# Sharing the closing RMS norm between VectorE and GpSimd, with the last square moved to VectorE and filler matmuls on TensorE

A Trainium2 kernel in raw Bass, reviewed for correctness before it was run.

## The reference

~~~python
import jax, jax.numpy as jnp
from jax import lax
import numpy as np
D_MODEL = 1024
BATCH = 1
SEQ = 512
DEPTH = 1
CHUNK = 64
EPS = 1e-6
ROPE_THETA = 10000.0
NEG_INF = -1e30
ATT_HEADS = 8
ATT_KV_HEADS = 2
ATT_HEAD_DIM = D_MODEL // ATT_HEADS
WINDOW = 128
WINDOW_CHUNKS = WINDOW // CHUNK
RET_HEADS = D_MODEL // 256
RET_QK_DIM = 256
RET_V_DIM = 512
PEER_HEADS = 8
N_KEYS = 128
N_EXPERTS = N_KEYS * N_KEYS
PEER_QUERY_DIM = 256
PEER_TOPK = 16
PEER_TOKEN_BLOCK = 128
PLE_DIM = 256
ATT_Q_W = ATT_HEADS * ATT_HEAD_DIM
ATT_KV_W = ATT_KV_HEADS * ATT_HEAD_DIM
RET_QK_W = RET_HEADS * RET_QK_DIM
RET_V_W = RET_HEADS * RET_V_DIM
IN_SPLITS = (ATT_Q_W, ATT_KV_W, ATT_KV_W, RET_QK_W, RET_QK_W, RET_V_W, RET_V_W, D_MODEL, D_MODEL)
IN_W = sum(IN_SPLITS)
kernel_name = "hybrid_swa_retention_peer_block"
def rms_norm(x, g):
    xf = x.astype(jnp.float32)
    y = xf * lax.rsqrt(jnp.mean(xf * xf, axis=-1, keepdims=True) + EPS)
    return (y * g.astype(jnp.float32)).astype(x.dtype)
def rope_tables(seq, dim):
    inv = 1.0 / (ROPE_THETA ** (jnp.arange(0, dim, 2, dtype=jnp.float32) / dim))
    ang = jnp.arange(seq, dtype=jnp.float32)[:, None] * inv[None, :]
    return jnp.cos(ang), jnp.sin(ang)
def apply_rope(t, cos, sin):
    t1, t2 = jnp.split(t.astype(jnp.float32), 2, axis=-1)
    c = cos[None, :, None, :]
    s = sin[None, :, None, :]
    return jnp.concatenate([t1 * c - t2 * s, t1 * s + t2 * c], axis=-1).astype(t.dtype)
def sliding_window_gqa(q, k, v, sinks):
    B, S, Hq, Dh = q.shape
    Hkv = k.shape[2]
    G = Hq // Hkv
    nc = S // CHUNK
    qc = q.reshape(B, nc, CHUNK, Hkv, G, Dh)
    def band(t):
        tc = t.reshape(B, nc, CHUNK, Hkv, Dh)
        shifted = [jnp.pad(tc, ((0, 0), (j, 0), (0, 0), (0, 0), (0, 0)))[:, :nc]
                   for j in range(WINDOW_CHUNKS - 1, -1, -1)]
        return jnp.concatenate(shifted, axis=2)
    kb, vb = band(k), band(v)
    scores = jnp.einsum('bcqhgd,bckhd->bchgqk', qc, kb,
                        preferred_element_type=jnp.float32) * (Dh ** -0.5)
    chunk_id = jnp.arange(nc)[:, None]
    key_offset = (WINDOW_CHUNKS - 1) - jnp.arange(WINDOW_CHUNKS * CHUNK)[None, :] // CHUNK
    valid = chunk_id >= key_offset
    scores = jnp.where(valid[None, :, None, None, None, :], scores, NEG_INF)
    sink = jnp.broadcast_to(sinks.astype(jnp.float32).reshape(1, 1, Hkv, G, 1, 1),
                            scores.shape[:-1] + (1,))
    probs = jax.nn.softmax(jnp.concatenate([scores, sink], axis=-1), axis=-1)[..., :-1]
    out = jnp.einsum('bchgqk,bckhd->bcqhgd', probs.astype(v.dtype), vb)
    return out.reshape(B, S, Hq * Dh)
def retention(q, k, v):
    B, S, H, dk = q.shape
    dv = v.shape[-1]
    nc = S // CHUNK
    log_gamma = jnp.log(1.0 - 2.0 ** (-5.0 - jnp.arange(H, dtype=jnp.float32)))
    pos = jnp.arange(CHUNK, dtype=jnp.float32)
    diff = pos[:, None] - pos[None, :]
    decay = jnp.where(diff >= 0,
                      jnp.exp(log_gamma[:, None, None] * jnp.maximum(diff, 0.0)[None]), 0.0)
    qf = q.astype(jnp.float32).reshape(B, nc, CHUNK, H, dk)
    kf = k.astype(jnp.float32).reshape(B, nc, CHUNK, H, dk) * (dk ** -0.5)
    vf = v.astype(jnp.float32).reshape(B, nc, CHUNK, H, dv)
    inner = jnp.einsum('bcnhd,bcmhd->bchnm', qf, kf) * decay[None, None]
    y_inner = jnp.einsum('bchnm,bcmhe->bcnhe', inner, vf)
    k_decay = jnp.exp(log_gamma[None, :] * (CHUNK - 1.0 - pos)[:, None])
    q_decay = jnp.exp(log_gamma[None, :] * (pos + 1.0)[:, None])
    chunk_decay = jnp.exp(log_gamma * CHUNK)
    def step(state, inp):
        qc, kc, vc = inp
        y = jnp.einsum('bnhd,bhde->bnhe', qc * q_decay[None, :, :, None], state)
        state = state * chunk_decay[None, :, None, None] + jnp.einsum(
            'bmhd,bmhe->bhde', kc * k_decay[None, :, :, None], vc)
        return state, y
    init = jnp.zeros((B, H, dk, dv), jnp.float32)
    _, y_cross = lax.scan(step, init, (jnp.swapaxes(qf, 0, 1), jnp.swapaxes(kf, 0, 1),
                                       jnp.swapaxes(vf, 0, 1)))
    y = y_inner + jnp.swapaxes(y_cross, 0, 1)
    return y.reshape(B, S, H, dv)
def peer(h, w_query, sub_keys, expert_down, expert_up):
    B, S, D = h.shape
    half = PEER_QUERY_DIM // 2
    q = (h @ w_query).reshape(B, S, PEER_HEADS, 2, half).astype(jnp.float32)
    sk = sub_keys.astype(jnp.float32)
    s1 = jnp.einsum('bshd,kd->bshk', q[..., 0, :], sk[0])
    s2 = jnp.einsum('bshd,kd->bshk', q[..., 1, :], sk[1])
    v1, i1 = lax.top_k(s1, PEER_TOPK)
    v2, i2 = lax.top_k(s2, PEER_TOPK)
    cand = (v1[..., :, None] + v2[..., None, :]).reshape(B, S, PEER_HEADS, PEER_TOPK * PEER_TOPK)
    cand_idx = (i1[..., :, None] * N_KEYS + i2[..., None, :]).reshape(B, S, PEER_HEADS, PEER_TOPK * PEER_TOPK)
    top_s, top_pos = lax.top_k(cand, PEER_TOPK)
    expert_idx = jnp.take_along_axis(cand_idx, top_pos, axis=-1)
    gates = jax.nn.softmax(top_s, axis=-1)
    n_tok = B * S
    nb = n_tok // PEER_TOKEN_BLOCK
    hk = PEER_HEADS * PEER_TOPK
    hb = h.reshape(nb, PEER_TOKEN_BLOCK, D)
    ib = expert_idx.reshape(nb, PEER_TOKEN_BLOCK, hk)
    gb = gates.reshape(nb, PEER_TOKEN_BLOCK, hk)
    def block(args):
        hx, idx, g = args
        u = jnp.take(expert_down, idx, axis=0)
        act = jax.nn.gelu(jnp.einsum('td,ted->te', hx, u, preferred_element_type=jnp.float32))
        vv = jnp.take(expert_up, idx, axis=0)
        return jnp.einsum('te,ted->td', (act * g).astype(hx.dtype), vv)
    y = lax.map(block, (hb, ib, gb))
    return y.reshape(B, S, D)
def setup_inputs(seed: int = 0) -> dict:
    key = jax.random.key(seed)
    ks = jax.random.split(key, 20)
    f32 = jnp.float32
    nrm = lambda k, shape, scale: jax.random.normal(k, shape, f32) * scale
    gain = lambda k, shape: 1.0 + 0.02 * jax.random.normal(k, shape, f32)
    return {
        "x": nrm(ks[0], (BATCH, SEQ, D_MODEL), 1.0),
        "p": nrm(ks[1], (DEPTH, BATCH, SEQ, PLE_DIM), 1.0),
        "mix_norm": gain(ks[2], (DEPTH, D_MODEL)),
        "w_in": nrm(ks[3], (DEPTH, D_MODEL, IN_W), D_MODEL ** -0.5),
        "attn_sinks": nrm(ks[4], (DEPTH, ATT_HEADS), 1.0),
        "w_o_att": nrm(ks[5], (DEPTH, ATT_Q_W, D_MODEL), ATT_Q_W ** -0.5),
        "w_o_ret": nrm(ks[6], (DEPTH, RET_V_W, D_MODEL), RET_V_W ** -0.5),
        "w_out": nrm(ks[7], (DEPTH, D_MODEL, D_MODEL), D_MODEL ** -0.5),
        "ffn_norm": gain(ks[8], (DEPTH, D_MODEL)),
        "w_peer_query": nrm(ks[9], (DEPTH, D_MODEL, PEER_HEADS * PEER_QUERY_DIM), D_MODEL ** -0.5),
        "peer_sub_keys": nrm(ks[10], (DEPTH, 2, N_KEYS, PEER_QUERY_DIM // 2), (PEER_QUERY_DIM // 2) ** -0.5),
        "peer_down": nrm(ks[11], (DEPTH, N_EXPERTS, D_MODEL), D_MODEL ** -0.5),
        "peer_up": nrm(ks[12], (DEPTH, N_EXPERTS, D_MODEL), PEER_HEADS ** -0.5),
        "ple_norm": gain(ks[13], (DEPTH, D_MODEL)),
        "w_ple_gate": nrm(ks[14], (DEPTH, D_MODEL, D_MODEL), D_MODEL ** -0.5),
        "w_ple_proj": nrm(ks[15], (DEPTH, PLE_DIM, D_MODEL), PLE_DIM ** -0.5),
        "final_norm": gain(ks[16], (D_MODEL,)),
    }
def reference(x, p, mix_norm, w_in, attn_sinks, w_o_att, w_o_ret, w_out, ffn_norm,
              w_peer_query, peer_sub_keys, peer_down, peer_up, ple_norm, w_ple_gate,
              w_ple_proj, final_norm):
    B, S, D = x.shape
    cos_a, sin_a = rope_tables(S, ATT_HEAD_DIM)
    cos_r, sin_r = rope_tables(S, RET_QK_DIM)
    split_points = [int(v) for v in np.cumsum(IN_SPLITS)[:-1]]
    for i in range(DEPTH):
        h = rms_norm(x, mix_norm[i])
        z = h @ w_in[i]
        aq, ak, av, rq, rk, rv, rg, ga, gr = jnp.split(z, split_points, axis=-1)
        aq = apply_rope(aq.reshape(B, S, ATT_HEADS, ATT_HEAD_DIM), cos_a, sin_a)
        ak = apply_rope(ak.reshape(B, S, ATT_KV_HEADS, ATT_HEAD_DIM), cos_a, sin_a)
        av = av.reshape(B, S, ATT_KV_HEADS, ATT_HEAD_DIM)
        y_att = sliding_window_gqa(aq, ak, av, attn_sinks[i]) @ w_o_att[i]
        rq = apply_rope(rq.reshape(B, S, RET_HEADS, RET_QK_DIM), cos_r, sin_r)
        rk = apply_rope(rk.reshape(B, S, RET_HEADS, RET_QK_DIM), cos_r, sin_r)
        rv = rv.reshape(B, S, RET_HEADS, RET_V_DIM)
        yr = retention(rq, rk, rv)
        mu = jnp.mean(yr, axis=-1, keepdims=True)
        var = jnp.mean(jnp.square(yr - mu), axis=-1, keepdims=True)
        yr = (yr - mu) * lax.rsqrt(var + EPS)
        yr = jax.nn.silu(rg.reshape(B, S, RET_HEADS, RET_V_DIM).astype(jnp.float32)) * yr
        y_ret = yr.reshape(B, S, RET_V_W).astype(x.dtype) @ w_o_ret[i]
        merged = jax.nn.sigmoid(ga) * y_att + jax.nn.sigmoid(gr) * y_ret
        x = x + merged @ w_out[i]
        x = x + peer(rms_norm(x, ffn_norm[i]), w_peer_query[i], peer_sub_keys[i],
                     peer_down[i], peer_up[i])
        gate = jax.nn.sigmoid(rms_norm(x, ple_norm[i]) @ w_ple_gate[i])
        x = x + gate * (p[i] @ w_ple_proj[i])
    return rms_norm(x, final_norm)
_drawn_inputs = setup_inputs
def setup_inputs(seed=0):
    import zlib
    import numpy as np
    out = dict(_drawn_inputs(seed))
    spreads = {}
    factors = {'attn_sinks': 8.0, 'ple_norm': 38.508, 'final_norm': 8.173}
    for name, (base, spread) in spreads.items():
        noise = np.random.default_rng([zlib.crc32(name.encode()), seed]).standard_normal(out[name].shape)
        drawn = base * np.exp(spread * noise) if base else spread * noise
        out[name] = __import__('jax').numpy.asarray(drawn.astype(out[name].dtype))
    for name, factor in factors.items():
        out[name] = (out[name] * factor).astype(out[name].dtype)
    return out
~~~

## The kernel before

This version passed the check below.

Parts that the change does not touch are left out, as marked.

~~~python
from contextlib import ExitStack
import numpy as np
import concourse.bass as bass
from concourse import mybir
F32 = mybir.dt.float32
F32R = mybir.dt.float32r
U32 = mybir.dt.uint32
ALU = mybir.AluOpType
ACT = mybir.ActivationFunctionType
AX_X, AX_XY = mybir.AxisListType.X, mybir.AxisListType.XY
D, S, CHUNK, EPS = 1024, 512, 64, 1e-6
AH, AKV, ADH = 8, 2, 128
RH, RDK, RDV = 4, 256, 512
PH, NKEY, TOPK = 8, 128, 16
PLE = 256
NEG = -1e30
P = 128
KT = D // P
TT = S // P
LOWEST = -3.0e38
AQ0, AK0, AV0 = 0, AH * ADH, AH * ADH + AKV * ADH
RQ0 = AV0 + AKV * ADH
# ... lines 23 to 26 left out
UW = 1024
RAW = 4
RING = 8
FILLERS = [("gr", KT - 2), ("gr", KT - 1), ("ga", 0), ("ga", 1)]
# ... lines 31 to 52 left out
UNITS = weight_units()
NU = len(UNITS)
UNIT = {k: n for n, k in enumerate(UNITS)}
DN0, UP0 = UNIT[("dn", 0)], UNIT[("up", 0)]
LEAD = 5
# ... lines 58 to 77 left out
OUT = {k: n for n, k in enumerate(projection_outputs())}
ASIDE = (("rk", 0), ("rk", 1))
SLOT = {k: n for n, k in enumerate(k for k in OUT if k not in ASIDE)}
LAST_UNIT = {}
# ... lines 82 to 92 left out
USED_AT = {}
# ... lines 94 to 99 left out
        _units = [LAST_UNIT[_k]]
    for _u in _units:
        USED_AT[_u] = _n
S_AT = [sum(S - P * i for i in range(j)) for j in range(TT)]
SMALL = 3 * P + 4 * KT + AH + 2 * NKEY
SCRATCH = 15104
HALVES = (slice(0, S // 2), slice(S // 2, S))
TD = S - P
TDT = TD // P
NX = 32
TZ = TD - NX
TG = 32
NTG = TD // TG
JQ = 4
STEP = 8
FIRST_Z = 7
EXP_AT, SELECT_AT = 4, 6
AHEAD = 2
RAW_Q = 4
NPAIR = PH * TOPK
WIDE_ROWS, NARROW = 4, 4
NWIDE = WIDE_ROWS * TOPK
NCAND = NWIDE + (TOPK - WIDE_ROWS) * NARROW
U_SLOTS = 4
V_SLOTS = 6
PLAIN_HEADS = 4
DOTS_DECODE, DOTS_HEAD = 2, 13
DOTS_EXP, DOTS_SELECT = 5, 5
DOTS_EARLY = (PH - 1) * DOTS_DECODE + (PH - PLAIN_HEADS) * DOTS_HEAD + DOTS_EXP + DOTS_SELECT
DOT_QUADS = ((1, 3, 5, 7, 9, 10, 11, 13, 14, 15),
             (0, 1, 3, 4, 5, 6, 8, 9, 10, 11, 13, 14, 15),
             (0, 1, 2, 3, 4, 5, 6, 8, 9, 10, 11, 12, 15),
             (0, 1, 3, 4, 5, 6, 8, 9, 10, 11, 13, 14, 15),
             (0, 1, 3, 4, 5, 6, 8, 9, 10, 11, 13, 14, 15),
             (0, 1, 3, 4, 5, 6, 8, 9, 10, 11, 13, 14, 15))
NMAIN = DOTS_EARLY + 3
NROWS = NPAIR + NX
REP_AT, TOK_AT, EXTRA_TURN = (0, 2), (2, 6), 5
NGATE = sum(map(len, DOT_QUADS))
NLAST = NROWS - DOTS_EARLY - NGATE
AXPY_LAG = 8
FETCH_AT = (3, 3, 4, 4, 5, 6, 7, 7, 8, 8, 9, 9, 10, 10, 11, 11, 12, 13, 14, 16, 17, 19, 20, 21, 22,
# ... lines 142 to 148 left out
def row_of(s):
    if NMAIN <= s < NMAIN + NX:
        return True, s - NMAIN
    return False, s if s < NMAIN else s - NX
def up_unit_of(n):
    return 15 * n // 16
FETCH_DOWN, FETCH_UP, ADD_UP_AT = {}, {}, {}
# ... lines 156 to 160 left out
def block_program(nc, xT_d, w_d, small_d, rope_r_d, decay_d, rope_a_d, mask_d, pT_d, down_d, up_d, out_d):
    gate_d = nc.dram_tensor("gate_scratch", (NTG, P, NKEY * TG), F32, kind="Internal").ap()
    act_d = nc.dram_tensor("act_scratch", (NKEY // 2, P, 2 * TD), F32, kind="Internal").ap()
    x_d = nc.dram_tensor("x_scratch", (P, KT, S), F32, kind="Internal").ap()
    with ExitStack() as ctx:
        def sb(name, shape, dt=F32):
            return ctx.enter_context(nc.sbuf_tensor(name, shape, dt))
        def sem(name):
            return ctx.enter_context(nc.semaphore(name))
        xT = sb("xT", [P, KT, S])
        raw = sb("raw", [P, RAW, UW])
        w_hi = sb("w_hi", [P, RING, UW], F32R)
        w_lo = sb("w_lo", [P, RING, UW], F32R)
        h_hi = sb("h_hi", [P, KT, S], F32R)
        h_lo = sb("h_lo", [P, KT, S], F32R)
        b_hi = sb("b_hi", [P, KT, S], F32R)
# ... lines 177 to 258 left out
        bank = ctx.enter_context(nc.psum_tensor("bank", [P, 8, 512], F32))
# ... lines 260 to 276 left out
        u_hi_ready, u_ready = sem("u_hi_ready"), sem("u_ready")
        sq_ready, sq_used, ss_done = sem("sq_ready"), sem("sq_used"), sem("ss_done")
        ms_ready, rms_ready = sem("ms_ready"), sem("rms_ready")
        inv_ready, spread_done = sem("inv_ready"), sem("spread_done")
        normed_ready = sem("normed_ready")
        h_hi_ready, h_ready = sem("h_hi_ready"), sem("h_ready")
        x_ready = sem("x_ready")
        rot_ready = sem("rot_ready")
        rs_done, rs_ready = sem("rs_done"), sem("rs_ready")
# ... lines 286 to 302 left out
        x_spilled, x_back = sem("x_spilled"), sem("x_back")
        ident_ready = sem("ident_ready")
        extra_ready, extra_dotted, extra_gelu = sem("extra_ready"), sem("extra_dotted"), sem("extra_gelu")
        extra_gated = sem("extra_gated")
        filled, copies_ready = sem("filled"), sem("copies_ready")
        htok_done, expert_ready, dot_done = sem("htok_done"), sem("expert_ready"), sem("dot_done")
        u_landed = [sem(f"u_landed{i}") for i in range(U_SLOTS)]
        v_landed = [sem(f"v_landed{i}") for i in range(V_SLOTS)]
        keysT_ready, dots_gelu, act_sparse_ready = sem("keysT_ready"), sem("dots_gelu"), sem("act_sparse_ready")
        axpy_done, up_tile_done = sem("axpy_done"), sem("up_tile_done")
        y_act_ready, y_dve_ready, yT_done = sem("y_act_ready"), sem("y_dve_ready"), sem("yT_done")
        z_done, act_ready = sem("z_done"), sem("act_ready")
        act_written = [sem("act_written0"), sem("act_written1")]
        gate_landed = [sem(f"gate_landed{i}") for i in range(3)]
        acts_landed = [sem(f"acts_landed{i}") for i in range(3)]
        wgt_ready, wgt_hi_ready, wgt_split = sem("wgt_ready"), sem("wgt_hi_ready"), sem("wgt_split")
        up_done, up_added = sem("up_done"), sem("up_added")
        p_hi_ready, p_split, pproj_ready = sem("p_hi_ready"), sem("p_split"), sem("pproj_ready")
        scaled_ready = sem("scaled_ready")
        final_ready, stored = sem("final_ready"), sem("stored")
        dve_step = sem("dve_step")
        block = ctx.enter_context(nc.Block())
        w_rounds = w_d[0:NU // RAW * RAW].rearrange("(r s) p n -> s r p n", s=RAW)
        gate_quads = gate_d.rearrange("g p (i b n) -> b i p g n", b=2, n=JQ * TG)
        act_quads = act_d.rearrange("(i b a) p n -> b i p a n", b=2, a=2)
        gate_pairs = gate_d.rearrange("(i b) p n -> b i p n", b=2)
        act_pairs = act_d.rearrange("(i a) p n -> a i p n", a=STEP // 2)
        def scattered(q):
            return bank[:, 2 + q % 2, :].rearrange("p (t j) -> p t j", t=4)
        keys_T = keysT.rearrange("p n (i b c) -> p n i b c", i=NTG // 2, b=2)
        gates_T = bank[:, 6, 0:TD].rearrange("p (i b c) -> p i b c", i=NTG // 2, b=2)
        iota_p = bank[:, 6, TD:S]
        idx_p, ids_p = bank[:, 7, 0:P], bank[:, 7, P:P + TOPK]
        u1_p, wide_p = bank[:, 6, 0:P].bitcast(U32), bank[:, 6, P:2 * P]
        val_p = bank[:, 6, 2 * P:2 * P + TT * TOPK].rearrange("p (t k) -> p t k", t=TT)
        gsum_p, raw_gates = bank[:, 6, 0:TT * PH], bank[:, 7, :]
        row_col = bank[:, 7, 2 * P:S].rearrange("p (h t a k) -> p h t a k", h=2, t=TT, a=2)
        h_tok = bank[:, 4:6, :].rearrange("p b n -> p (b n)")
        y_sparse = bank[:, 4:6, :].rearrange("p b n -> p (b n)")
        UP_BANKS = ((6, 7), (2, 3), (0, 1))
        YT_BANKS = (6, 7, 2, 3, 4, 5, 6, 7)
# ... lines 344 to 347 left out
        def last_gate(x):
            return bank[:, 5 - 3 * x, HALVES[x]]
        def wait_output(eng, key):
            eng.wait_ge(proj_done, OUT[key] + 1)
# ... lines 352 to 358 left out
                eng.wait_ge(proj_done, USED_AT[u] + 1)
        def free_of(key):
            return pg_free if key[0] == "pg" else proj_free[SLOT[key] % 2]
        @block.sync
        def _(sp):
            sp.dma_start(raw[:, 0, :], w_d[0]).then_inc(landed[0], 16)
            sp.dma_start(small[:, :], small_d).then_inc(small_landed, 16)
            for i in range(KT // 2):
                sp.dma_start(xT[:, 2 * i:2 * i + 2, :], xT_d[:, 2 * i:2 * i + 2, :]).then_inc(x_landed[i], 16)
            for s in range(1, RAW):
                sp.dma_start(raw[:, s, :], w_d[s]).then_inc(landed[s], 16)
            with sp.Fori(1, NU // RAW) as r:
                for s in range(RAW):
                    sp.wait_ge(lo_done, RAW * r + (s - RAW + 1))
                    sp.dma_start(raw[:, s, :], w_rounds[s][r]).then_inc(landed[s], 16)
            for u in range(NU // RAW * RAW, NU):
                sp.wait_ge(lo_done, u - RAW + 1)
                sp.dma_start(raw[:, u % RAW, :], w_d[u]).then_inc(landed[u % RAW], 16)
            for k in range(KT):
                sp.wait_ge(final_ready, k + 1)
                sp.dma_start(out_d[:, k, :], final[:, k, :]).then_inc(stored, 16)
            sp.wait_ge(stored, 16 * KT)
        @block.gpsimd
        def _(pool):
            def lower(s):
                return nc.gpsimd.tensor_tensor(w_lo[:, s, :], raw[:, s % RAW, :], w_hi[:, s, :].bitcast(F32),
                                               ALU.subtract)
            first = min(FETCH_DOWN) // RING
            with pool.Fori(0, first) as r:
                for s in range(RING):
                    pool.wait_ge(hi_done, RING * r + (s + 1))
                    lower(s).then_inc(lo_done, 1)
            for u in range(first * RING, NU):
                pool.wait_ge(hi_done, u + 1)
                lower(u % RING).then_inc(lo_done, 1)
                for r in FETCH_DOWN.get(u, ()):
                    extra, n = row_of(r)
                    if r == 0:
                        pool.wait_ge(x_spilled, 16)
                        pool.wait_ge(sq_ready, 2 * KT)
                        pool.wait_ge(h_ready, 3 * KT)
                    if extra:
                        pool.wait_ge(extra_ready, 1)
                    elif n % TOPK == 0:
                        pool.wait_ge(expert_ready, n // TOPK + 1)
                    if r >= U_SLOTS:
                        pool.wait_ge(dot_done, r - U_SLOTS + 1)
                    ids = expert_extra if extra else expert_of
                    pool.indirect_dma_start(u_ring[:, r % U_SLOTS, :], None, down_d,
                                            bass.IndirectOffsetOnAxis(ap=ids[:, n:n + 1], axis=0)
                                            ).then_inc(u_landed[r % U_SLOTS], 16)
                for n in FETCH_UP.get(u, ()):
                    if n == 0:
                        for b in range(2):
                            pool.wait_ge(gate_written[b], 16 * (NTG // 2))
                        pool.wait_ge(p_split, 2)
                    if n >= V_SLOTS:
                        pool.wait_ge(axpy_done, n - V_SLOTS + 1)
                    pool.indirect_dma_start(v_slot(n), None, up_d,
                                            bass.IndirectOffsetOnAxis(ap=expert_of[:, n:n + 1], axis=0)
                                            ).then_inc(v_landed[n % V_SLOTS], 16)
        @block.scalar
        def _(sc):
            ahead = [0]
            tiles = [0]
            def upper(u, u_mod):
                s = u_mod % RAW
                sc.wait_ge(landed[s], 4 * (u - s) + 16)
                if isinstance(u, int) and u >= RING:
                    wait_used(sc, u - RING)
                nc.scalar.activation(w_hi[:, u_mod, :], raw[:, s, :], ACT.Copy).then_inc(hi_done, 1)
            def run_ahead(u):
                while ahead[0] <= min(u, NU - 1):
                    upper(ahead[0], ahead[0] % RING)
                    ahead[0] += 1
            def output(key):
                run_ahead(LAST_UNIT[key] + 4)
                wait_output(sc, key)
                return proj_bank(key)
            def to_tile(key, func):
# ... lines 439 to 453 left out
            def square(r, k):
                if k >= 3:
                    sc.wait_ge(sq_used, (KT - 1) * r + k - 2)
                elif k > 0 and r > 0:
                    sc.wait_ge(sq_used, (KT - 1) * r)
                dst = sq[:, k % 2, :] if k else ssum_p if r < 2 else ssum
                nc.scalar.activation(dst, xT[:, k, :], ACT.Square).then_inc(sq_ready, 1)
            def gained_upper(r, k, dst):
                nc.scalar.activation(dst[:, k, :], xT[:, k, :], ACT.Copy,
                                     scale=gains[:, r, k:k + 1]).then_inc(u_hi_ready, 1)
            def root(r):
                sc.wait_ge(ms_ready, r + 1)
                nc.scalar.activation(rms4, rms4, ACT.Sqrt).then_inc(rms_ready, 1)
            def norm_upper(r, k):
                sc.wait_ge(normed_ready, KT * r + k + 1)
                nc.scalar.activation(h_hi[:, k, :], normed[:, k % 2, :], ACT.Copy).then_inc(h_hi_ready, 1)
            run_ahead(0)
            sc.wait_ge(small_landed, 16)
# ... lines 472 to 486 left out
            def transposed_upper(i, cs):
                for c in cs:
                    sc.wait_ge(tr_done, 4 * i + c + 1)
                    nc.scalar.activation(b_hi[:, c, :], bank[:, 6 + c % 2, :], ACT.Copy).then_inc(b_hi_ready, 1)
            for i in range(RH):
                if i > 0:
# ... lines 493 to 499 left out
                for t in range(TT):
                    src = output(("rv", i, t))
                    if i > 0 and t == 0:
                        sc.wait_ge(y_done, TT * i)
                    nc.scalar.activation(r_v_hi[:, t, :], src, ACT.Copy).then_inc(rv_hi_ready, 1)
                    if i > 0 and t == 0:
                        transposed_upper(i - 1, (2, 3))
# ... lines 507 to 517 left out
            for t in range(TT):
                src = output(("av", t))
                nc.scalar.activation(a_v[:, t, :], src[:, 0:AKV * ADH], ACT.Copy).then_inc(av_ready, 1)
                sc.wait_ge(av_ready, t + 1)
                sc.sem_inc(free_of(("av", t)), 1)
# ... lines 523 to 528 left out
            for i in range(AH + 4):
# ... lines 530 to 541 left out
                if 0 <= i - 3 < AH:
# ... lines 543 to 546 left out
                    nc.scalar.activation(a_pT.rearrange("p t b q -> p (t b q)"),
                                         bank[:, 5:7, :].rearrange("p a b -> p (a b)"), ACT.Copy).then_inc(pT_ready, 1)
                if 0 <= i - 4 < AH:
                    h = i - 4
                    if i == AH + 3:
                        run_ahead(UNIT[FILLERS[3]] + 4)
                    sc.wait_ge(pv_done, h + 1)
                    nc.scalar.activation(b_hi[:, h, :], bank[:, 7, :], ACT.Copy).then_inc(b_hi_ready, 1)
            nc.scalar.activation(ident_r[:, :], ident, ACT.Copy).then_inc(ident_ready, 1)
            for m in range(1, KT):
                to_tile(("ga", m), ACT.Sigmoid)
            for m in range(KT):
                sc.wait_ge(yacc_ready, RH * KT + m + 1)
                nc.scalar.activation(h_hi[:, m, :], merged(m), ACT.Copy).then_inc(h_hi_ready, 1)
                run_ahead(UNIT[("ga", KT - 1)] + 4 + m)
            for m in range(KT):
                run_ahead(UNIT[("out", m)] + 4)
                sc.wait_ge(x_ready, m + 1)
                gained_upper(1, m, b_hi)
                square(1, m)
            sc.dma_start(x_d, xT[:, :, :]).then_inc(x_spilled, 16)
            def key_scores(m):
                sc.wait_ge(ks_done, m + 1)
                if m >= 8:
                    sc.wait_ge(s12_free, m - 7)
                nc.scalar.activation(s12[:, m % 8].rearrange("p t k -> p (t k)"), bank[:, 2 + m % 2, :],
                                     ACT.Copy).then_inc(s12_ready, 1)
            run_ahead(UNIT[("pq", 0)] + 4)
            root(1)
# ... lines 576 to 584 left out
            for m in range(RAW_Q, 2 * PH):
                src = output(("pq", m))
                sc.wait_ge(ks_done, m - 1)
                nc.scalar.activation(tile2[:, m % 2, :], src, ACT.Copy).then_inc(qp_ready, 1)
                sc.wait_ge(qp_ready, m + 1)
                sc.sem_inc(free_of(("pq", m)), 1)
# ... lines 591 to 609 left out
            def stage_gates(j, q):
# ... lines 611 to 614 left out
                nc.scalar.activation(stage[:, b, :, t:t + 4], scattered(q).rearrange("p t j -> p j t"),
                                     ACT.Copy).then_inc(stage_ready, 1)
            def store_gates(j, b):
                sc.wait_ge(stage_ready, 16 * j + 8 * (b + 1))
# ... lines 619 to 650 left out
            for c in range(STEP):
                if c < 2:
                    copies, h = ((copies_hi, h_hi), (copies_lo, h_lo))[c]
                    nc.scalar.activation(copies.rearrange("p k (g t) -> p k g t", t=NX),
                                         h[:, :, TZ:TD].unsqueeze(2).to_broadcast([P, KT, P // NX, NX]),
                                         ACT.Copy).then_inc(copies_ready, 1)
                if c == EXP_AT:
                    sc.wait_ge(top_ready, 1)
                    nc.scalar.activation(gate_s.rearrange("p t n -> p (t n)"), raw_gates,
                                         ACT.Exp).then_inc(gexp_ready, 1)
                if c == SELECT_AT:
                    sc.wait_ge(selT_done, 1)
                    for n in range(2):
                        nc.scalar.activation(keysT[:, n, :], bank[:, 2 + n, 0:TD], ACT.Copy).then_inc(keysT_ready, 1)
                    nc.scalar.activation(gates_s, bank[:, 6, 0:TD], ACT.Copy).then_inc(keysT_ready, 1)
                gelu(FIRST_Z, c)
            gate_odd(0, 1)
# ... lines 668 to 677 left out
            for k in range(2):
                nc.scalar.activation(b_hi[:, 6 + k, :], pT[:, k, :], ACT.Copy).then_inc(p_hi_ready, 1)
            def weight_upper(e, c):
                sc.wait_ge(wgt_ready, e + 1)
                if not isinstance(e, int) or e >= 4:
                    sc.wait_ge(up_done, e - 3)
                nc.scalar.activation(b_hi[:, c % 4, 0:TD], wgt[:, c % 2, :], ACT.Copy).then_inc(wgt_hi_ready, 1)
            def up_turn(i):
                last = i == NKEY // STEP - 1
# ... lines 687 to 712 left out
            sc.wait_ge(wgt_ready, NKEY - STEP)
            sc.dma_start(xT[:, :, :], x_d).then_inc(x_back, 16)
            up_turn(NKEY // STEP - 1)
            ahead[0] = UP0 + NKEY + LEAD
            def evict(t, b, at):
                nc.scalar.activation(y_tok[:, t, at], bank[:, b, :], ACT.Copy).then_inc(y_act_ready, 1)
            sc.wait_ge(wgt_ready, NKEY)
            sc.wait_ge(axpy_done, NPAIR)
# ... lines 721 to 727 left out
            def embed(m):
                src = output(("pp", m))
                nc.scalar.activation(pproj[m], src, ACT.Copy).then_inc(pproj_ready, 1)
                sc.wait_ge(pproj_ready, m + 1)
                sc.sem_inc(free_of(("pp", m)), 1)
            for k in range(KT):
                sc.wait_ge(up_added, k + 1)
                gained_upper(2, k, h_hi)
                if k > 0:
                    embed(k - 1)
            embed(KT - 1)
            for k in range(KT):
                square(2, k)
            run_ahead(UNIT[("pg", 0)] + 4)
            root(2)
            for m in range(KT - 1):
                run_ahead(UNIT[("pg", m)] + 4)
                sc.wait_ge(scaled_ready, m + 1)
                z = tile2[:, (tiles[0] + m) % 2, :]
                nc.scalar.activation(z, z, ACT.Sigmoid).then_inc(tile_ready, 1)
                sc.wait_ge(x_ready, KT + m + 1)
                square(3, m)
            z = tile2[:, (tiles[0] + KT - 1) % 2, :]
            for x in range(2):
                sc.wait_ge(scaled_ready, KT + x)
                nc.scalar.activation(z[:, HALVES[x]], z[:, HALVES[x]], ACT.Sigmoid).then_inc(tile_ready, 1)
                sc.wait_ge(x_ready, 2 * KT + x)
                if x == 0:
                    sc.wait_ge(sq_used, (KT - 1) * 3 + KT - 3)
                nc.scalar.activation(sq[:, (KT - 1) % 2, HALVES[x]], xT[:, KT - 1, HALVES[x]], ACT.Square).then_inc(sq_ready, 1)
            root(3)
        @block.tensor
        def _(pe):
            def mm3(out, a_hi, a_lo, c_hi, c_lo, first, last):
                nc.tensor.matmul(out, a_hi, c_hi, start=first, stop=False)
                nc.tensor.matmul(out, a_hi, c_lo, start=False, stop=False)
                return nc.tensor.matmul(out, a_lo, c_hi, start=False, stop=last)
            def bank_free(key):
                n = SLOT.get(key, 0)
                if key[0] == "pg":
                    if key[1] < 4:
                        pe.wait_ge(up_added, YT_BANKS.index(2 + key[1]) + 1)
                    else:
                        pe.wait_ge(pg_free, key[1] - 3)
                elif n >= 2:
                    pe.wait_ge(proj_free[n % 2], n // 2)
            def columns(key, r_hi, r_lo, kt=KT, u=None, at=0, width=P, tiles=None, at_tile={}):
                u = UNIT[key] if u is None else u
                pe.wait_ge(lo_done, u + 1)
                bank_free(key)
                s = u % RING
                for k in range(kt):
                    if tiles is not None:
                        pe.wait_ge(tiles[0], tiles[1] + k + 1)
                    if k in at_tile:
                        at_tile[k]()
                    o = k * width + at
                    ins = mm3(proj_bank(key), w_hi[:, s, o:o + P], w_lo[:, s, o:o + P],
                              r_hi[:, k, :], r_lo[:, k, :], k == 0, k == kt - 1)
                ins.then_inc(proj_done, 1)
            def tokens(keys, u0, nu, ts=range(TT), tiles=None):
                pe.wait_ge(lo_done, u0 + nu)
                s = u0 % RING
                assert s + nu <= RING
                for t in ts:
                    bank_free(keys[t])
                    o = proj_bank(keys[t])[:, 0:nu * P]
                    for k in range(KT):
                        if tiles is not None and t == 0:
                            pe.wait_ge(tiles[0], tiles[1] + k + 1)
                        ins = mm3(o, h_hi[:, k, P * t:P * t + P], h_lo[:, k, P * t:P * t + P],
                                  w_hi[:, s:s + nu, k * P:k * P + P], w_lo[:, s:s + nu, k * P:k * P + P],
                                  k == 0, k == KT - 1)
                    ins.then_inc(proj_done, 1)
            def add_up(r):
                pe.wait_ge(sq_used, (KT - 1) * (r + 1) - (r == 3))
                for t in range(TT):
                    ins = nc.tensor.matmul(bank[:, 7, t:t + 1], ssum[:, P * t:P * t + P], ones[:, 0:1],
                                           start=r < 3 or t == 0, stop=r < 3)
                if r == 3:
                    for t in range(TT):
                        if t % 2 == 0:
                            pe.wait_ge(sq_ready, KT * (r + 1) + t // 2)
                        ins = nc.tensor.matmul(bank[:, 7, t:t + 1], sq[:, (KT - 1) % 2, P * t:P * t + P],
                                               ones[:, 0:1], start=False, stop=t == TT - 1)
                ins.then_inc(ss_done, 1)
            def spread(r):
                pe.wait_ge(inv_ready, r + 1)
                for t in range(TT):
                    ins = nc.tensor.matmul(bank[:, 7, P * t:P * t + P], inv4[:, t:t + 1].to_broadcast([P, P]), ident,
                                           start=True, stop=True)
                ins.then_inc(spread_done, 1)
            def transposes(i, cs):
                pe.wait_ge(gn_done, TT * (i + 1))
                for c in cs:
                    n = 4 * i + c
                    if n >= 2:
                        pe.wait_ge(b_ready, n - 1)
                    for t in range(TT):
                        ins = nc.tensor.transpose(bank[:, 6 + c % 2, P * t:P * t + P],
                                                  r_g[:, t, P * c:P * c + P], ident)
                    ins.then_inc(tr_done, 1)
            def retention_out(i):
# ... lines 831 to 835 left out
            for i in range(RH):
# ... lines 837 to 843 left out
                else:
                    for kind in ("rq", "rk"):
                        for n in range(2):
                            columns((kind, 2 * i + n), h_hi, h_lo)
                    transposes(i - 1, (0, 1))
                    tokens(values, UNIT[("rv", 4 * i)], 4, ts=(0,))
# ... lines 850 to 852 left out
                for j in range(TT):
                    for c in range(2):
                        ins = nc.tensor.matmul(bank[:, 2 + j, 0:S - P * j], r_k[:, c, P * j:P * j + P],
                                               r_q[:, c, P * j:S], start=c == 0, stop=c == 1)
                    ins.then_inc(rs_done, 1)
# ... lines 858 to 868 left out
            for n in range(AKV):
                columns(("ak", n), h_hi, h_lo)
            tokens([("av", t) for t in range(TT)], UNIT[("av", 0)], AKV)
            transposes(RH - 1, (0, 1))
# ... lines 873 to 957 left out
            key_scores(2 * PH - 1)
            def down(i, c, halfway=None):
                e = STEP * i + c
                pe.wait_ge(lo_done, e + (DN0 + 1))
# ... lines 962 to 1043 left out
            for k in range(KT):
                if k >= 6:
                    pe.wait_ge(up_added, k - 5)
                for t in range(TT):
                    ins = nc.tensor.transpose(bank[:, YT_BANKS[k], P * t:P * t + P], y_tok[:, t, P * k:P * k + P], ident)
                ins.then_inc(yT_done, 1)
            pe.wait_ge(p_split, 2)
            def embed(m):
                columns(("pp", m), b_hi[:, 6:8], b_lo[:, 4:6], kt=2, u=UNIT[("pp", m // 4)], at=P * (m % 4),
                        width=4 * P)
            for m in range(KT):
                embed(m)
            for m in range(KT - 1):
                columns(("pg", m), h_hi, h_lo, tiles=(u_ready, 2 * KT) if m == 0 else None,
                        at_tile={KT // 2: lambda: add_up(2)} if m == 1 else {})
                if m == 1:
                    spread(2)
            last = UNIT[("pg", KT - 1)]
            pe.wait_ge(lo_done, last + 1)
            for x in range(2):
                pe.wait_ge(pg_free, KT - 4 + x)
                for k in range(KT):
                    ins = mm3(last_gate(x), w_hi[:, last % RING, P * k:P * k + P], w_lo[:, last % RING, P * k:P * k + P],
                              h_hi[:, k, HALVES[x]], h_lo[:, k, HALVES[x]], k == 0, k == KT - 1)
                ins.then_inc(proj_done, 1)
            add_up(3)
            spread(3)
        @block.vector
        def _(ve):
            steps = [0]
            tiles = [0]
            def step(ins):
                steps[0] += 1
                ins.then_inc(dve_step, 1)
                ve.wait_ge(dve_step, steps[0])
            counts = {}
            def mark(ins, signal):
                counts[signal.name] = counts.get(signal.name, 0) + 1
                ins.then_inc(signal, 1)
                ve.wait_ge(signal, counts[signal.name])
            tt, ts, stt = nc.vector.tensor_tensor, nc.vector.tensor_scalar, nc.vector.scalar_tensor_tensor
            done = [0]
            def dot():
                r = done[0]
                done[0] += 1
                extra, n = row_of(r)
# ... lines 1090 to 1103 left out
            def gained_lower(r, k, lo, hi):
                ve.wait_ge(u_hi_ready, KT * r + k + 1)
                stt(out=lo[:, k, :], in0=xT[:, k, :], scalar=gains[:, r, k:k + 1], in1=hi[:, k, :].bitcast(F32),
                    op0=ALU.mult, op1=ALU.subtract).then_inc(u_ready, 1)
            def add_square(r, k):
                if k > 0:
                    ve.wait_ge(sq_ready, KT * r + k + 1)
                    if k > 1:
                        ve.wait_ge(sq_used, (KT - 1) * r + k - 1)
                    total = ssum if r >= 2 else ssum_p
                    tt(ssum if k == KT - 1 else total, total, sq[:, k % 2, :], ALU.add).then_inc(sq_used, 1)
            def norm_scale(r):
                ve.wait_ge(ss_done, r + 1)
                mark(ts(rms4, bank[:, 7, 0:TT], 1.0 / D, EPS, ALU.mult, ALU.add), ms_ready)
                ve.wait_ge(rms_ready, r + 1)
                mark(nc.vector.reciprocal(inv4, rms4), inv_ready)
                ve.wait_ge(spread_done, r + 1)
                if r < 3:
                    step(nc.vector.tensor_copy(rrms, bank[:, 7, :]))
            def norm(r, between):
                def scale(k):
                    mark(stt(out=normed[:, k % 2, :], in0=xT[:, k, :], scalar=gains[:, r, k:k + 1], in1=rrms_p,
                             op0=ALU.mult, op1=ALU.mult), normed_ready)
                scale(0)
# ... lines 1128 to 1481 left out
            for m in range(KT + 2):
                if m < KT:
                    ve.wait_ge(yT_done, m + 1)
                    tt(xT[:, m, :], bank[:, YT_BANKS[m], :], xT[:, m, :], ALU.add).then_inc(up_added, 1)
                if m > 1:
                    gained_lower(2, m - 2, h_lo, h_hi)
            for m in range(KT):
                add_square(2, m)
            norm_scale(2)
            for m in range(KT - 1):
                key = ("pg", m)
                wait_output(ve, key)
                mark(tt(tile2[:, tiles[0] % 2, :], proj_bank(key), rrms, ALU.mult), scaled_ready)
                ve.sem_inc(free_of(key), 1)
                if m > 0:
                    add_square(3, m - 1)
                z = next_tile()
                ve.wait_ge(pproj_ready, m + 1)
                step(tt(prod, z, pproj[m], ALU.mult))
                mark(tt(xT[:, m, :], xT[:, m, :], prod, ALU.add), x_ready)
            m = KT - 1
            z = tile2[:, tiles[0] % 2, :]
            ve.wait_ge(pproj_ready, KT)
            for x, a in enumerate(HALVES):
                ve.wait_ge(proj_done, OUT[("pg", m)] + 1 + x)
                mark(tt(z[:, a], last_gate(x), rrms[:, a], ALU.mult), scaled_ready)
                if x == 0:
                    add_square(3, m - 1)
                ve.wait_ge(tile_ready, tiles[0] + 1 + x)
                step(tt(prod[:, a], z[:, a], pproj[m][:, a], ALU.mult))
                mark(tt(xT[:, m, a], xT[:, m, a], prod[:, a], ALU.add), x_ready)
            norm_scale(3)
            for k in range(KT):
                stt(out=final[:, k, :], in0=xT[:, k, :], scalar=gains[:, 3, k:k + 1], in1=bank[:, 7, :],
                    op0=ALU.mult, op1=ALU.mult).then_inc(final_ready, 1)
def constants():
    f = np.float32
    def rope(dim):
        inv = (f(1.0) / np.power(f(10000.0), np.arange(0, dim, 2, dtype=f) / f(dim))).astype(f)
        ang = np.arange(S, dtype=f)[None, :] * inv[:, None]
        return np.cos(ang).astype(f), np.sin(ang).astype(f)
    c, s = rope(RDK)
    rope_r = np.stack([c, s], 1)
    c, s = rope(ADH)
    rope_a = np.stack([np.concatenate([c, c]), np.concatenate([-s, s])], 1)
    n = np.arange(S)[None, :] - np.arange(P)[:, None]
    decay = np.zeros((RH, P, S), f)
    for h in range(RH):
        gamma = np.log(1.0 - 2.0 ** (-5.0 - h))
        decay[h] = np.where(n >= 0, np.exp(gamma * np.maximum(n, 0)) * RDK ** -0.5, 0.0)
    q = np.arange(P)[:, None] // CHUNK
    k = np.arange(2 * P)[None, :] // CHUNK
    mask = np.zeros((P, TT, 2 * P), f)
    mask[:] = np.where((k == q + 1) | (k == q + 2), 0.0, NEG)[:, None, :]
    mask[:, 0, 0:P] = NEG
    eye = np.eye(P, dtype=f)
# ... lines 1538 to 1540 left out
def kernel(**inputs):
# ... lines 1542 to 1564 left out
    def to_columns(x, tiles):
        return np.ascontiguousarray(x.reshape(S, tiles, P).transpose(2, 1, 0))
    gains = np.stack([a["mix_norm"][0], a["ffn_norm"][0], a["ple_norm"][0], a["final_norm"]])
    gains = gains.reshape(4, KT, P).transpose(2, 0, 1).reshape(P, 4 * KT)
    sinks = np.broadcast_to(a["attn_sinks"][0], (P, AH))
    sub_keys = a["peer_sub_keys"][0].transpose(2, 0, 1).reshape(P, 2 * NKEY)
    small = np.ascontiguousarray(np.concatenate([fixed, gains, sinks, sub_keys], 1))
    nc = bacc.Bacc("TRN2", target_bir_lowering=False, num_devices=1, dynamic_dma_scratch_size=1024)
    arrays = {
# ... lines 1574 to 1577 left out
    args = [nc.dram_tensor(k, v.shape, F32, kind="ExternalInput").ap() for k, v in arrays.items()]
    args.append(nc.dram_tensor("outT", (P, KT, S), F32, kind="ExternalOutput").ap())
# ... lines 1580 to 1583 left out
~~~

## The change

The change shortens the kernel's tail. VectorE squares the last x tile itself, which saves a hop to ScalarE, and filler matmuls keep TensorE active while it waits. GpSimd takes output tiles 6 and 7: it applies the gain as soon as each x tile is final, then multiplies by the reciprocal RMS. TensorE spreads that RMS a second time into bank 6 and ScalarE copies it to SBUF, because GpSimd cannot read PSUM. The stores are interleaved so that both producers feed the DMA queue.

~~~diff
--- before.py
+++ after.py
@@ -114,8 +114,9 @@
 STEP = 8
 FIRST_Z = 7
 EXP_AT, SELECT_AT = 4, 6
 AHEAD = 2
+FINAL_DVE = 6
 RAW_Q = 4
 NPAIR = PH * TOPK
 WIDE_ROWS, NARROW = 4, 4
 NWIDE = WIDE_ROWS * TOPK
@@ -317,10 +318,11 @@
         acts_landed = [sem(f"acts_landed{i}") for i in range(3)]
         wgt_ready, wgt_hi_ready, wgt_split = sem("wgt_ready"), sem("wgt_hi_ready"), sem("wgt_split")
         up_done, up_added = sem("up_done"), sem("up_added")
         p_hi_ready, p_split, pproj_ready = sem("p_hi_ready"), sem("p_split"), sem("pproj_ready")
+        rows_spread, twice_spread = sem("rows_spread"), sem("twice_spread")
         scaled_ready = sem("scaled_ready")
-        final_ready, stored = sem("final_ready"), sem("stored")
+        final_ready, final_pool, stored = sem("final_ready"), sem("final_pool"), sem("stored")
         dve_step = sem("dve_step")
         block = ctx.enter_context(nc.Block())
         w_rounds = w_d[0:NU // RAW * RAW].rearrange("(r s) p n -> s r p n", s=RAW)
         gate_quads = gate_d.rearrange("g p (i b n) -> b i p g n", b=2, n=JQ * TG)
@@ -373,10 +375,13 @@
                     sp.dma_start(raw[:, s, :], w_rounds[s][r]).then_inc(landed[s], 16)
             for u in range(NU // RAW * RAW, NU):
                 sp.wait_ge(lo_done, u - RAW + 1)
                 sp.dma_start(raw[:, u % RAW, :], w_d[u]).then_inc(landed[u % RAW], 16)
-            for k in range(KT):
-                sp.wait_ge(final_ready, k + 1)
+            for k in (0, 6, 1, 2, 3, 7, 4, 5):
+                if k < FINAL_DVE:
+                    sp.wait_ge(final_ready, k + 1)
+                else:
+                    sp.wait_ge(final_pool, k - FINAL_DVE + 1)
                 sp.dma_start(out_d[:, k, :], final[:, k, :]).then_inc(stored, 16)
             sp.wait_ge(stored, 16 * KT)
         @block.gpsimd
         def _(pool):
@@ -416,8 +421,14 @@
                         pool.wait_ge(axpy_done, n - V_SLOTS + 1)
                     pool.indirect_dma_start(v_slot(n), None, up_d,
                                             bass.IndirectOffsetOnAxis(ap=expert_of[:, n:n + 1], axis=0)
                                             ).then_inc(v_landed[n % V_SLOTS], 16)
+            for k in range(FINAL_DVE, KT):
+                pool.wait_ge(x_ready, KT + k + 1 + (k == KT - 1))
+                nc.gpsimd.tensor_scalar(final[:, k, :], xT[:, k, :], gains[:, 3, k:k + 1], None, ALU.mult)
+            pool.wait_ge(rows_spread, 1)
+            for k in range(FINAL_DVE, KT):
+                nc.gpsimd.tensor_tensor(final[:, k, :], final[:, k, :], rrms, ALU.mult).then_inc(final_pool, 1)
         @block.scalar
         def _(sc):
             ahead = [0]
             tiles = [0]
@@ -750,13 +761,11 @@
             z = tile2[:, (tiles[0] + KT - 1) % 2, :]
             for x in range(2):
                 sc.wait_ge(scaled_ready, KT + x)
                 nc.scalar.activation(z[:, HALVES[x]], z[:, HALVES[x]], ACT.Sigmoid).then_inc(tile_ready, 1)
-                sc.wait_ge(x_ready, 2 * KT + x)
-                if x == 0:
-                    sc.wait_ge(sq_used, (KT - 1) * 3 + KT - 3)
-                nc.scalar.activation(sq[:, (KT - 1) % 2, HALVES[x]], xT[:, KT - 1, HALVES[x]], ACT.Square).then_inc(sq_ready, 1)
             root(3)
+            sc.wait_ge(twice_spread, 1)
+            nc.scalar.activation(rrms, bank[:, 6, :], ACT.Copy).then_inc(rows_spread, 1)
         @block.tensor
         def _(pe):
             def mm3(out, a_hi, a_lo, c_hi, c_lo, first, last):
                 nc.tensor.matmul(out, a_hi, c_hi, start=first, stop=False)
@@ -798,16 +807,21 @@
                         ins = mm3(o, h_hi[:, k, P * t:P * t + P], h_lo[:, k, P * t:P * t + P],
                                   w_hi[:, s:s + nu, k * P:k * P + P], w_lo[:, s:s + nu, k * P:k * P + P],
                                   k == 0, k == KT - 1)
                     ins.then_inc(proj_done, 1)
+            def keep_busy(n):
+                for _ in range(n):
+                    nc.tensor.matmul(bank[:, 6, HALVES[0]], h_hi[:, 0, 0:P], h_hi[:, 0, HALVES[0]], start=True, stop=True)
             def add_up(r):
                 pe.wait_ge(sq_used, (KT - 1) * (r + 1) - (r == 3))
                 for t in range(TT):
                     ins = nc.tensor.matmul(bank[:, 7, t:t + 1], ssum[:, P * t:P * t + P], ones[:, 0:1],
                                            start=r < 3 or t == 0, stop=r < 3)
                 if r == 3:
                     for t in range(TT):
                         if t % 2 == 0:
+                            if t > 0:
+                                keep_busy(8)
                             pe.wait_ge(sq_ready, KT * (r + 1) + t // 2)
                         ins = nc.tensor.matmul(bank[:, 7, t:t + 1], sq[:, (KT - 1) % 2, P * t:P * t + P],
                                                ones[:, 0:1], start=False, stop=t == TT - 1)
                 ins.then_inc(ss_done, 1)
@@ -1066,9 +1080,14 @@
                     ins = mm3(last_gate(x), w_hi[:, last % RING, P * k:P * k + P], w_lo[:, last % RING, P * k:P * k + P],
                               h_hi[:, k, HALVES[x]], h_lo[:, k, HALVES[x]], k == 0, k == KT - 1)
                 ins.then_inc(proj_done, 1)
             add_up(3)
+            keep_busy(5)
             spread(3)
+            for t in range(TT):
+                ins = nc.tensor.matmul(bank[:, 6, P * t:P * t + P], inv4[:, t:t + 1].to_broadcast([P, P]), ident,
+                                       start=True, stop=True)
+            ins.then_inc(twice_spread, 1)
         @block.vector
         def _(ve):
             steps = [0]
             tiles = [0]
@@ -1509,10 +1528,11 @@
                     add_square(3, m - 1)
                 ve.wait_ge(tile_ready, tiles[0] + 1 + x)
                 step(tt(prod[:, a], z[:, a], pproj[m][:, a], ALU.mult))
                 mark(tt(xT[:, m, a], xT[:, m, a], prod[:, a], ALU.add), x_ready)
+                tt(sq[:, m % 2, a], xT[:, m, a], xT[:, m, a], ALU.mult).then_inc(sq_ready, 1)
             norm_scale(3)
-            for k in range(KT):
+            for k in range(FINAL_DVE):
                 stt(out=final[:, k, :], in0=xT[:, k, :], scalar=gains[:, 3, k:k + 1], in1=bank[:, 7, :],
                     op0=ALU.mult, op1=ALU.mult).then_inc(final_ready, 1)
 def constants():
     f = np.float32
~~~

## The check

The check is the build for the chip, then a run in the instruction-level simulator with its race detector on. The run must end, and the outputs must be finite and agree with the reference within bounds. The ways it can end:

A. it passes
B. a data race: two accesses to the same memory (SBUF, PSUM or DRAM) that nothing orders, a PSUM bank conflict among them
C. a semaphore race: a wait that different increments can meet, or an increment or clear that is not ordered with a wait and can change what the wait sees
D. deadlock or hang: instructions wait on each other for ever, whether the build finds the cycle, the simulator stops, or the run times out
E. NaN or inf turns up in an output or on the way
F. wrong values: finite, but they differ from the reference by more than the check allows
G. a read of memory that was never written or still holds another tile's data, or an access out of bounds
H. the build refuses the kernel: no space, an operand or instruction that the hardware rules do not allow, or a check of the builder such as low-precision accumulation
I. the chip stops the program with an error

## The review, before the run

**`sq_ready`, now incremented by two engines.** Rounds 0 to 2 give 24, and ScalarE's `square(3, 0..6)` brings it to 31. VectorE adds 32 and 33. Before adding 32 it runs `add_square(3, 6)`, which waits for `sq_ready >= 31`, so the two engines' increments cannot swap. TensorE waits for 32 and 33 in `add_up(3)`, which matches.

**`sq[:, 1]`.** Its previous contents are tile 5, read by `add_square(3, 5)`, which brings `sq_used` to 26. `add_square(3, 6)` waits for 26 before VectorE overwrites the slot. The xT read behind the new multiply is covered by `mark(..., x_ready)`. TensorE may read columns 0–255 while VectorE writes 256–511; these are disjoint.

**`x_ready`.** The first round gives 8, tiles 0 to 6 give 9 to 15, and the two halves of tile 7 give 16 and 17. GpSimd waits for 15 at k=6 and 17 at k=7. Both are exact.

**Bank 6.** Its last earlier reader is VectorE's `up_added` for k=6. TensorE has since waited for all of `u_ready` up to 24, which VectorE issues after those adds. The last gate uses banks 5 and 2, and the sums and first spread use bank 7. The filler never touches the open accumulation in bank 7. The second spread rewrites all 512 columns, and ScalarE reads only after `twice_spread`. VectorE reads bank 7 meanwhile, so no bank is shared.

**`rrms`.** VectorE's last reads are the two `scaled_ready` multiplies. ScalarE's rewrite follows `twice_spread`, which follows `inv_ready` 4, so it is ordered. VectorE's final loop reads bank 7 directly. GpSimd waits for `rows_spread`, and its operands are SBUF.

**Stores.** `final_ready` reaches 6 and `final_pool` reaches 2. The permutation covers all eight tiles, and the final wait of 128 holds.

**Deadlock.** The chain is add_up, ms, root, inv, spread, second spread, ScalarE copy, GpSimd, store. ScalarE issues `root(3)` before waiting for `twice_spread`. There is no cycle.

**Numerics.** `(x*gain)*rrms` keeps the order of the fused instruction. The square is the same product on another engine.

**Operands.** The filler uses matching F32R operands, a 256-column output in one bank, and start and stop both set. `tensor_scalar` with a `[P,1]` gain and no second scalar looks ordinary.

**Least trusted: GpSimd reading its own `final`.** `tensor_scalar(final[:, k, :], ...)` carries no increment, and the later `tensor_tensor(final[:, k, :], final[:, k, :], rrms, ...)` waits only for `rows_spread`, which says nothing about the first write. VectorE code here waits on itself for such dependencies in `step` and `mark`. The Trainium skill's GPSIMD page gives each core the same 16 partitions of every instruction and asks for a wait when a different core wrote the data. Both instructions use the same 128 partitions, so each core reads only what it wrote, in its own order. One other GpSimd instruction also sits between each write and its read. A detector that treats all engines like VectorE would report a race here.

**Second doubt: where `final` lives.** GpSimd now writes `final[:, 6]` while TensorE may still read `h_hi`, `h_lo` and the last weight slot. The old code wrote `final` only after all of that. The definition is not shown. If `final` views `h_hi` or `h_lo`, this is a race; over `b_hi` or `y_tok` it would be safe, since their last readers precede `x_ready` 15.

Neither doubt is fully closed by a shown line, but the per-core order and the otherwise exact counting favour a pass.

A 0.55, B 0.34, C 0.02, D 0.01, E 0.01, F 0.02, G 0.01, H 0.03, I 0.01

Forecast: A

## The result

The version failed with a data race.

~~~text
RaceCondition: Single-core race (core 0)
READ(scr) without proper synchronization with prior op WRITE(scr) which is Pool instruction #699, but this READ is only synchronized with Pool instructions through #697.
Prior Instruction I-1893 :  PL TensorScalarPtr wait:S[x_ready]>=15 out=[dt.float32@scr_set+3072:[[15104, 128], [1, 512]]] in=[dt.float32@xT_set+3072:[[4096, 128], [1, 512]], dt.float32@small_set+414:[[680, 128], [1, 1]]] op0=AluOpType.mult reverse0=False op1=AluOpType.bypass reverse1=False apply_transpose=False is_tensor_scalar_addr=False is_scalar_tensor_tensor=False is_tensor_tensor_scan=False negate_second_output=False 
Current Instruction I-1897 :  PL TensorTensor wait:S[rows_spread]>=1 out=[dt.float32@scr_set+3072:[[15104, 128], [1, 512]]] in=[dt.float32@scr_set+3072:[[15104, 128], [1, 512]], dt.float32@scr_set+10752:[[15104, 128], [1, 512]]] op=AluOpType.mult  update:S[final_pool]++1
~~~

## The repair

A later version passed the same check. Against the failing version:

~~~diff
--- before.py
+++ after.py
@@ -313,19 +313,19 @@
         axpy_done, up_tile_done = sem("axpy_done"), sem("up_tile_done")
         y_act_ready, y_dve_ready, yT_done = sem("y_act_ready"), sem("y_dve_ready"), sem("yT_done")
         z_done, act_ready = sem("z_done"), sem("act_ready")
         act_written = [sem("act_written0"), sem("act_written1")]
         gate_landed = [sem(f"gate_landed{i}") for i in range(3)]
         acts_landed = [sem(f"acts_landed{i}") for i in range(3)]
         wgt_ready, wgt_hi_ready, wgt_split = sem("wgt_ready"), sem("wgt_hi_ready"), sem("wgt_split")
         up_done, up_added = sem("up_done"), sem("up_added")
         p_hi_ready, p_split, pproj_ready = sem("p_hi_ready"), sem("p_split"), sem("pproj_ready")
-        rows_spread, twice_spread = sem("rows_spread"), sem("twice_spread")
+        rows_spread, twice_spread, pool_scaled = sem("rows_spread"), sem("twice_spread"), sem("pool_scaled")
         scaled_ready = sem("scaled_ready")
         final_ready, final_pool, stored = sem("final_ready"), sem("final_pool"), sem("stored")
         dve_step = sem("dve_step")
         block = ctx.enter_context(nc.Block())
         w_rounds = w_d[0:NU // RAW * RAW].rearrange("(r s) p n -> s r p n", s=RAW)
         gate_quads = gate_d.rearrange("g p (i b n) -> b i p g n", b=2, n=JQ * TG)
         act_quads = act_d.rearrange("(i b a) p n -> b i p a n", b=2, a=2)
         gate_pairs = gate_d.rearrange("(i b) p n -> b i p n", b=2)
         act_pairs = act_d.rearrange("(i a) p n -> a i p n", a=STEP // 2)
@@ -418,19 +418,21 @@
                             pool.wait_ge(gate_written[b], 16 * (NTG // 2))
                         pool.wait_ge(p_split, 2)
                     if n >= V_SLOTS:
                         pool.wait_ge(axpy_done, n - V_SLOTS + 1)
                     pool.indirect_dma_start(v_slot(n), None, up_d,
                                             bass.IndirectOffsetOnAxis(ap=expert_of[:, n:n + 1], axis=0)
                                             ).then_inc(v_landed[n % V_SLOTS], 16)
             for k in range(FINAL_DVE, KT):
                 pool.wait_ge(x_ready, KT + k + 1 + (k == KT - 1))
-                nc.gpsimd.tensor_scalar(final[:, k, :], xT[:, k, :], gains[:, 3, k:k + 1], None, ALU.mult)
+                nc.gpsimd.tensor_scalar(final[:, k, :], xT[:, k, :], gains[:, 3, k:k + 1], None, ALU.mult
+                                        ).then_inc(pool_scaled, 1)
+            pool.wait_ge(pool_scaled, KT - FINAL_DVE)
             pool.wait_ge(rows_spread, 1)
             for k in range(FINAL_DVE, KT):
                 nc.gpsimd.tensor_tensor(final[:, k, :], final[:, k, :], rrms, ALU.mult).then_inc(final_pool, 1)
         @block.scalar
         def _(sc):
             ahead = [0]
             tiles = [0]
             def upper(u, u_mod):
                 s = u_mod % RAW
~~~

## Which parts matter

Each of these was run through the same check:

- only the part of the repair at lines 322 to 322 (from `rows_spread, twice_spread = sem("rows_spread"), sem("twice_spread")`) of the failing version: failed with a data race, as before

## Why

The fault is in the new GpSimd tail. The first loop issues `nc.gpsimd.tensor_scalar(final[:, k, :], xT[:, k, :], gains[:, 3, k:k + 1], None, ALU.mult)`, which increments no semaphore. The second loop issues `nc.gpsimd.tensor_tensor(final[:, k, :], final[:, k, :], rrms, ALU.mult)`, which reads those bytes back. The only wait between the loops is `pool.wait_ge(rows_spread, 1)`.

The message fits the k=6 trip of each loop. An output offset of 3072 is 6 × 512, and xT has the same offset. The gain offset is 414 = 3·128 + 3·8 + 6, since the gains follow 3·128 columns in `small`. The prior instruction waits for `S[x_ready]>=15`, which is KT + 6 + 1. The current one waits for `S[rows_spread]>=1` and updates `final_pool`.

`rows_spread` cannot stand in for completion of the first write. ScalarE increments it after copying bank 6. That copy waits for `twice_spread`, which TensorE raises after waiting for `inv_ready`. The chain goes back to VectorE's squares and x tiles, and nothing in it waits for GpSimd's `tensor_scalar`. Neither that instruction nor any GpSimd instruction issued between it and the read has an increment, so nothing could wait for it.

The chain does pass through TensorE waits on `lo_done`, which GpSimd raises. This is a likely reason why the read counts as ordered after some Pool instructions, through #697, but not after #699. Which instruction #697 is cannot be counted from the printed lines.

Program order on the one engine is not enough for this detector. It asks for a wait that covers the writer's completion. Both instructions touch the same 128 partitions, and the race was still reported.

The repair adds `.then_inc(pool_scaled, 1)` to each `tensor_scalar` and `pool.wait_ge(pool_scaled, KT - FINAL_DVE)` before the second loop. KT − FINAL_DVE is 8 − 6 = 2, which is all the increments there are. The wait therefore passes only when both scaled tiles have been written, and it covers k=6 and k=7 together. This is a true completion order and does more than hide the pair from the checker.

Declaring `pool_scaled` is needed, but orders nothing by itself. With only that line the version failed with a data race as before. The increment and the wait do the work. By reading, neither would do alone: an increment without a wait orders nothing, and a wait without increments never ends. These two cases were not run.

The repair leaves the rest of the change as it was, and the repaired version passes. The square on VectorE, the filler matmuls, the second spread into bank 6, ScalarE's copy into `rrms` and the interleaved stores were therefore not the cause.

The evidence does not settle whether the k=7 pair would be reported by itself. It has the same form, but only the k=6 report is shown.

## On a chip

Harm on the chip is not shown. The Trainium skill's "GPSIMD Engine Reference" warns of stale reads when a different core wrote the partitions, whereas here both instructions cover the same 128 partitions and each core reads only its own. The page also says that completion does not hold back the next Pool instruction, and it does not state that a core's own write has landed before its next read, so the missing wait is not shown to be safe either.

## The review in hindsight

The review named the cause exactly: the unmarked `tensor_scalar`, the read back of `final`, and a wait on `rows_spread`, which "says nothing about the first write". It even wrote that "A detector that treats all engines like VectorE would report a race here." It then chose A.

The step that went wrong is "the per-core order and the otherwise exact counting favour a pass". The per-core argument concerns what the hardware might do, and the review let it outweigh its own doubt although nothing shown says that the race detector credits it. The intervening GpSimd instruction was offered as further comfort, though nothing shown makes that an ordering.

The code gave a hint against it. In the printed GpSimd block of the passing version, the compute instruction is `lower`, which reads `raw` and `w_hi` and writes `w_lo`. No printed GpSimd instruction there read an earlier one's output unguarded, so there was no passing precedent. VectorE, by contrast, guards such reads with `step` and `mark`.

The second doubt, that `final` might overlap `h_hi` or `h_lo`, was fair to raise. The message places `final` in `scr`, with `rrms` at another offset. Nothing in the result contradicts the review's reading of `sq_ready`, `x_ready`, bank 6 and the stores: the repair left those lines unchanged and passed.

## What to carry to other kernels

When a change gives an engine such as GpSimd or VectorE two dependent instructions, look for a wait or an explicit drain that covers the first one's completion before the second, even on one engine with identical partitions. A wait on another engine's signal does not order the pair when nothing in that signal's chain waits for the first write to complete. In this check, GpSimd program order did not count as synchronisation, even with another GpSimd instruction in between. An argument about how the hardware splits the work does not show that the race detector accepts it.
